# A change to a kernel

A Trainium2 kernel in raw Bass. Each change is traced through the code before it is run; then its result is given, and at the end why.

## The inputs

From the reference program:

~~~python
D_MODEL = 2048
BATCH = 1
SEQ = 256
DEPTH = 1
HEAD_DIM = 128
MIX_WIDTH = D_MODEL
N_HEADS_DIFF = MIX_WIDTH // (2 * HEAD_DIM)
N_HEADS_DIL = MIX_WIDTH // (2 * HEAD_DIM)
DIFF_QK_DIM = HEAD_DIM // 2
DIFF_WIDTH = N_HEADS_DIFF * HEAD_DIM
DIL_WIDTH = N_HEADS_DIL * HEAD_DIM
IN_COLS = 3 * DIFF_WIDTH + 3 * DIL_WIDTH
D_FF = 4 * D_MODEL
DILATION_CONFIGS = ((128, 1), (512, 4), (2048, 16))
BLOCK = 128
ROPE_THETA = 10000.0
LN_EPS = 1e-5
SUBLN_EPS = 1e-5
NEG = -1e30
DEEPNORM_ALPHA = (2.0 * DEPTH) ** 0.25
DEEPNORM_BETA = (8.0 * DEPTH) ** -0.25
kernel_name = "hymba_diffattn_dilated_sqrelu_deepnorm"
_drawn_inputs = setup_inputs
def setup_inputs(seed: int = 0) -> dict:
    key = jax.random.key(seed)
    ks = jax.random.split(key, 16)
    f32 = jnp.float32
    x = jax.random.normal(ks[0], (BATCH, SEQ, D_MODEL), f32)
    w_in = jax.random.normal(ks[1], (DEPTH, D_MODEL, IN_COLS), f32) * D_MODEL ** -0.5
    col_scale = jnp.concatenate([
        jnp.ones((2 * DIFF_WIDTH,), f32), jnp.full((DIFF_WIDTH,), DEEPNORM_BETA, f32),
        jnp.ones((2 * DIL_WIDTH,), f32), jnp.full((DIL_WIDTH,), DEEPNORM_BETA, f32)])
    w_in = w_in * col_scale
    lambda_q1 = 0.1 * jax.random.normal(ks[2], (DEPTH, DIFF_QK_DIM), f32)
    lambda_k1 = 0.1 * jax.random.normal(ks[3], (DEPTH, DIFF_QK_DIM), f32)
    lambda_q2 = 0.1 * jax.random.normal(ks[4], (DEPTH, DIFF_QK_DIM), f32)
    lambda_k2 = 0.1 * jax.random.normal(ks[5], (DEPTH, DIFF_QK_DIM), f32)
    subln_g = 1.0 + 0.02 * jax.random.normal(ks[6], (DEPTH, HEAD_DIM), f32)
    w_out = jax.random.normal(ks[7], (DEPTH, MIX_WIDTH, D_MODEL), f32) * (MIX_WIDTH ** -0.5 * DEEPNORM_BETA)
    ln1_g = 1.0 + 0.02 * jax.random.normal(ks[8], (DEPTH, D_MODEL), f32)
    ln1_b = 0.02 * jax.random.normal(ks[9], (DEPTH, D_MODEL), f32)
    w_ff1 = jax.random.normal(ks[10], (DEPTH, D_MODEL, D_FF), f32) * (D_MODEL ** -0.5 * DEEPNORM_BETA)
    w_ff2 = jax.random.normal(ks[11], (DEPTH, D_FF, D_MODEL), f32) * (D_FF ** -0.5 * DEEPNORM_BETA)
    ln2_g = 1.0 + 0.02 * jax.random.normal(ks[12], (DEPTH, D_MODEL), f32)
    ln2_b = 0.02 * jax.random.normal(ks[13], (DEPTH, D_MODEL), f32)
    return {"x": x, "w_in": w_in, "lambda_q1": lambda_q1, "lambda_k1": lambda_k1,
            "lambda_q2": lambda_q2, "lambda_k2": lambda_k2, "subln_g": subln_g,
            "w_out": w_out, "ln1_g": ln1_g, "ln1_b": ln1_b, "w_ff1": w_ff1,
            "w_ff2": w_ff2, "ln2_g": ln2_g, "ln2_b": ln2_b}
def setup_inputs(seed=0):
    import zlib
    import numpy as np
    out = dict(_drawn_inputs(seed))
    spreads = {}
    factors = {'lambda_k2': 6.302,
     'subln_g': 22.287,
     'ln1_g': 7.801,
     'ln1_b': 7.542,
     'ln2_g': 8.483,
     'ln2_b': 8.076}
    for name, (base, spread) in spreads.items():
        noise = np.random.default_rng([zlib.crc32(name.encode()), seed]).standard_normal(out[name].shape)
        drawn = base * np.exp(spread * noise) if base else spread * noise
        out[name] = __import__('jax').numpy.asarray(drawn.astype(out[name].dtype))
    for name, factor in factors.items():
        out[name] = (out[name] * factor).astype(out[name].dtype)
    return out
~~~

## The kernel

This version passes the check below. Parts that the changes do not touch are left out, as marked.

~~~python
import concourse.bass as bass
import numpy as np
from concourse import mybir
P = 128
F32 = mybir.dt.float32
F32R = mybir.dt.float32r
ALU = mybir.AluOpType
ACT = mybir.ActivationFunctionType
AX = mybir.AxisListType
SEQ, D_MODEL, D_FF, HEAD_DIM = 256, 2048, 8192, 128
TT = SEQ // P
HEADS = D_MODEL // HEAD_DIM
# ... lines 13 to 16 left out
NC = 512
CHUNKS = D_MODEL // NC
CHUNKS_FF = D_FF // NC
KU = 2
SLOTS = 4
UPH = KT // KU
GROUPS = 4
PER_GROUP = HEADS // GROUPS
IN_CHUNKS = 3 * GROUPS
U_OUT = UPH * IN_CHUNKS
U_FF1 = U_OUT + UPH * CHUNKS
TPC = NC // P
# ... lines 29 to 43 left out
IN_PLAN = []
# ... lines 45 to 47 left out
IN_UNITS = [(c, k) for c, (which, group, half) in enumerate(IN_PLAN)
            for k in range(UPH if which == 2 else KT // KQ)]
CHUNK_END = [max(u for u, (c, k) in enumerate(IN_UNITS) if c == i) for i in range(len(IN_PLAN))]
ROPE_CHUNK = [i for i, (which, group, half) in enumerate(IN_PLAN) if which < 2]
VALUE_CHUNK = [i for i, (which, group, half) in enumerate(IN_PLAN) if which == 2]
# ... lines 53 to 79 stand in the diff
TAIL = 3
LAST_PIECES = [(0, slice(0, 1024)), (0, slice(1024, 2048)), (1, slice(0, 512)),
               (1, slice(512, 1024)), (1, slice(1024, 1536)), (1, slice(1536, 1792)),
               (1, slice(1792, 2048))]
LAMBDA_INIT = 0.8 - 0.6
EPS = 1e-5
ALPHA = 2.0 ** 0.25
# ... lines 87 to 96 left out
def constant_table():
    table = np.zeros((P, T_COLS), np.float32)
    table[:, T_ID:T_ID + P] = np.eye(P, dtype=np.float32)
    for at, dim in ((T_ROPE_A, HALF_DIM), (T_ROPE_B, HEAD_DIM)):
# ... lines 101 to 104 left out
        for n, whole in enumerate((np.concatenate([cos, cos], 1), np.concatenate([-sin, sin], 1))):
# ... lines 106 to 108 left out
    count = np.zeros((SEQ, SEQ))
    for window, dilation in DILATION_CONFIGS:
        count += causal & ((t - u) % dilation == 0) & (t - u <= window)
    for at, added in ((T_MASK_A, np.where(causal, 0.0, NEG)),
                      (T_MASK_B, np.where(count > 0, np.log(np.maximum(count, 1)), NEG))):
# ... lines 114 to 118 left out
def hybrid_layer(nc, x, x_turned, w_in, lq1, lk1, lq2, lk2, subln_g, w_out, ln1_g, ln1_b, w_ff1, w_ff2,
                 ln2_g, ln2_b, table, out):
    base = -(-nc.sbuf_base // 64) * 64
    KB = 1024
    def at(name, shape, dtype, offset):
        return nc.alloc_sbuf_tensor_at(name, shape, dtype, offset=base + offset)
    w_raw = at("w_raw", [P, SLOTS, KU * NC], F32, 0)
# ... lines 126 to 132 stand in the diff
    x1T = at("x1T", [P, KT, 2, SEQ], F32R, X0)
    x1T_hi, x1T_lo = x1T[:, :, 0, :], x1T[:, :, 1, :]
    H0 = X0 + 32 * KB
    hid = at("hid", [P, 96 * KB // 4], F32R, H0)
    zeros = at("zeros", [P, P], F32, H0)
# ... lines 138 to 152 left out
    qT = at("qT", [P, 2, PER_GROUP, SEQ], F32, X0)
    kT = at("kT", [P, 2, PER_GROUP, SEQ], F32, X0 + 8 * KB)
    v_sb = at("v_sb", [P, TT, NC], F32, X0 + 16 * KB)
# ... lines 156 to 171 stand in the diff
    squares = at("squares", [P, TT, P], F32, A0 + 22 * KB)
    def part(first, n):
        return small[:, first:first + n]
    neg_max, row_sum = part(0, 4), part(4, 4)
    inv_sums = [part(8, 4), part(100, 4)]
# ... lines 177 to 182 left out
    stats = part(48, TT * CHUNKS * 6)
# ... lines 184 to 189 left out
    low_ps, high_ps = bank("low_ps", 0, 2 * TT), bank("high_ps", 4, 2 * TT)
# ... lines 191 to 196 left out
    def sem(name):
        sems[name] = nc.alloc_semaphore(name)
        return sems[name]
# ... lines 200 to 204 left out
    w_rounded, w_split, w_used = sem("w_rounded"), sem("w_split"), sem("w_used")
# ... lines 206 to 210 left out
    powers_ready, zeroed = sem("powers_ready"), sem("zeroed")
    y1_loaded, x_rounded, x_split = sem("y1_loaded"), sem("x_rounded"), sem("x_split")
    turned, turn_rounded, turn_split = sem("turned"), sem("turn_rounded"), sem("turn_split")
    proj_done, v_copied = sem("proj_done"), sem("v_copied")
    rope_terms, roped = sem("rope_terms"), sem("roped")
    low_copied, qk_summed, rotated = sem("low_copied"), sem("qk_summed"), sem("rotated")
    scores_done, masked, max_found = sem("scores_done"), sem("masked"), sem("max_found")
    exp_done, sum_inverted = sem("exp_done"), sem("sum_inverted")
    diff_scaled, combined = sem("diff_scaled"), sem("combined")
    probs_turned, probsT_copied = sem("probs_turned"), sem("probsT_copied")
    pv_done, squared = sem("pv_done"), sem("squared")
    mean_ready, root_ready, scale_ready = sem("mean_ready"), sem("root_ready"), sem("scale_ready")
    o_ready, o_turned = sem("o_ready"), sem("o_turned")
    mix_rounded, mix_split = sem("mix_rounded"), sem("mix_split")
    out_done, y1_summed, y1_stats = sem("out_done"), sem("y1_summed"), sem("y1_stats")
    moments, var_ready, std_ready = sem("moments"), sem("var_ready"), sem("std_ready")
    centred, x1_ready = sem("centred"), sem("x1_ready")
# ... lines 228 to 239 stand in the diff
    out_d = out.rearrange("b (t p) d -> p (b t) d", p=P)
    def by_unit(w):
        return w.rearrange("l (u k p) (c n) -> p (l u) k c n", k=KU, p=P, n=NC)
    w_qk_d = w_in.rearrange("l (u k p) (c n) -> p (l u) k c n", k=KQ, p=P, n=2 * P)
    w_in_d, w_out_d, w_ff1_d = by_unit(w_in), by_unit(w_out), by_unit(w_ff1)
    w_ff2_d = w_ff2.rearrange("l (t p) (h n) -> p (l t) h n", p=P, n=HALF)
    def ff1_raw(n):
        u = U_FF1 + n
        return (n % SLOTS, u // SLOTS) if n < FF1_PART else ((n + 2) % SLOTS, u // SLOTS)
# ... lines 249 to 270 stand in the diff
        g, part = i // 3, i % 3
        return 6 * (g // 2) + 2 * part + g % 2
    def load_chunk_unit(sp, w, u, row, chunk, slot, back=SLOTS):
        if u >= SLOTS:
            sp.wait_ge(w_split, u - (back - 1))
        dst = w_raw[:, slot, :].rearrange("p (k n) -> p k n", k=KU)
        sp.dma_start(dst, w[:, row, :, chunk, :]).then_inc(w_loaded[slot], 16)
    def load_in_unit(sp, u):
        c, k = IN_UNITS[u]
        which, group, half = IN_PLAN[c]
# ... lines 281 to 285 left out
        sp.dma_start(w_raw[:, u % SLOTS, :].rearrange("p (k n) -> p k n", k=KQ),
                     w_qk_d[:, k, :, 2 * chunk + half, :]).then_inc(w_loaded[u % SLOTS], 16)
    def sync_program(sp):
# ... lines 289 to 305 left out
        sp.wait_ge(w_used, U_OUT + OUT_END[1])
# ... lines 307 to 316 left out
        for q in range(PART_END):
            load_pair(sp, q)
        for i in range(*FF_PARTS[1]):
            for k in range(UPH):
                load_late_unit(sp, i, k)
# ... lines 322 to 329 stand in the diff
        for i, (tt, cols) in enumerate(LAST_PIECES):
            sp.wait_ge(y2_ready, i + 1)
            sp.dma_start(out_d[:, tt, cols], y1[:, tt, cols]).then_inc(stored, 16)
        sp.wait_ge(stored, 16 * len(LAST_PIECES))
# ... lines 334 to 340 stand in the diff
        sp.dma_start(w_raw[:, slot, :].rearrange("p (k n) -> p k n", k=KU),
                     w_ff1_d[:, k, :, i, :]).then_inc(w_loaded[slot], 16)
    def load_pair(sp, q):
        p, t = PAIRS[q]
        part, half = PASSES[p]
        first = q - (PART_END if part else 0)
        if first < 2:
# ... lines 348 to 357 stand in the diff
    def tensor_program(pe):
        def warm_up(count):
            for _ in range(count):
                pe.matmul(proj_ps[1][:, 0, 0:P], zeros[:, :], zeros[:, :], start=True, stop=True)
        def transpose_piece(i):
# ... lines 363 to 366 left out
            for t in range(TPC):
                k = c * TPC + t
                ins = pe.transpose(piece_ps[i % 4][:, t * P:(t + 1) * P],
                                   y1[:, tt, k * P:(k + 1) * P], ident_t[:, :])
            ins.then_inc(turned, 1)
        def half_products(k, home, left_hi, left_lo, acc, cols, kts, tt):
            right_hi, right_lo, slot = home
            toks = slice(tt * P, (tt + 1) * P)
            for kk in range(KU):
                t = KU * k + kk
                hi, lo = left_hi(t), left_lo(t)
# ... lines 378 to 382 left out
                ins = pe.matmul(acc[:, tt, 0:cols], lo[:, toks], right_hi[:, slot, w],
                                start=False, stop=(t == kts - 1))
            return ins
        def products(u, k, left_hi, left_lo, acc, cols, kts, free=None, tok_done=None, tts=(0, 1),
# ... lines 387 to 391 left out
            for tt in tts:
# ... lines 393 to 395 left out
                ins = half_products(k, home or (w_hi, w_lo, slot), left_hi, left_lo, acc, cols,
# ... lines 397 to 401 left out
        def tok_by_tok(unit, first, count, inside=None):
# ... lines 403 to 407 left out
        def score(h):
# ... lines 409 to 413 left out
            for m in range(maps_of(h)):
                rows = slice(m * width, (m + 1) * width)
                for tt in range(TT):
                    ins = pe.matmul(scores_ps[:, m, keys_of(tt)],
# ... lines 418 to 478 left out
        def first_unit(k):
            for kk in range(KU):
# ... lines 481 to 491 left out
                for tt in range(TT):
                    ins = pe.matmul(proj_ps[0][:, tt, :], xT_hi[:, t, tt * P:(tt + 1) * P],
# ... lines 494 to 535 left out
        after = {(1, UPH - 4): 0, (1, UPH - 2): 1}
        tok_by_tok(lambda k, tts: out_unit(UPH * (CHUNKS - 1) + k, tts), UPH - BY_TOK, BY_TOK,
                   {when: lambda i=i: transpose_piece(i) for when, i in after.items()})
        def first_ff1_unit(k, tts=(0, 1)):
            def free(tt):
                pe.wait_ge(y1_summed, TT * (CHUNKS - 2) + tt + 1)
            for tt in tts:
                pe.wait_ge(turn_split, PIECES.index((tt, KU * k // TPC)) + 1)
            products(U_FF1 + k, k, lambda t: x1T_hi[:, t, :], lambda t: x1T_lo[:, t, :], acc_ps, NC,
                     KT, free, ff1_done, tts, home=(side_hi, side_lo, k) if k < SLOTS else None)
        def turn_hidden():
            pe.wait_ge(hid_squared, 1)
            dst = scores_ps.rearrange("p b n -> p (b n)")
            for t in range(TPC):
                for tt in range(TT):
                    ins = pe.transpose(dst[:, t * SEQ + tt * P:t * SEQ + (tt + 1) * P],
                                       relu[:, tt, t * P:(t + 1) * P], ident_t[:, :])
            ins.then_inc(hid_turned, 1)
        def hidden_unit(i, k, banks):
# ... lines 555 to 564 stand in the diff
            slot = k % SLOTS
            for b in (2, 3, 0, 1) if i == 1 else range(TPC):
                if k == 0 and i == 1 and b == 0:
                    pe.wait_ge(relu_done, TT)
                for kk in range(KU):
# ... lines 570 to 581 left out
                    else:
                        of_lo()
                        ins = of_hi()
            ins.then_inc(w_used, 1)
        def three(acc, c, block, right_hi, right_lo, start, stop):
            hi, lo = hid_block(c, block, False), hid_block(c, block, True)
# ... lines 588 to 659 stand in the diff
        for i in range(1, FF_PARTS[0][1]):
            for k in range(UPH):
                hidden_unit(i, k, banks_of(i))
# ... lines 663 to 666 left out
        for i in range(*FF_PARTS[1]):
            for k in range(UPH):
                hidden_unit(i, k, banks_of(i))
        for q in range(PART_END, len(PAIRS) - TAIL):
            pair_group(q)
# ... lines 672 to 678 stand in the diff
    def scalar_program(act):
        def round_unit(u, slot, lap, back=SLOTS, units=1):
            act.wait_ge(w_loaded[slot], 16 * lap)
            if u >= SLOTS:
                act.wait_ge(w_used, u - (back - 1))
            act.activation(w_hi[:, slot, :], w_raw[:, slot, :], ACT.Copy).then_inc(w_rounded, units)
        def round_spare(n, slot, lap, hi):
            act.wait_ge(w_loaded[slot], 16 * lap)
            act.activation(hi[:, n, :], w_raw[:, slot, :], ACT.Copy).then_inc(w_rounded, 1)
        def step(n):
            round_unit(n + SLOTS, n % SLOTS, n // SLOTS + 2)
        def ahead_mlp(first, k, back=SLOTS, units=1):
            round_unit(first + (k + SLOTS), k % SLOTS, first // SLOTS + (k // SLOTS + 1),
                       back=back, units=units)
# ... lines 693 to 707 left out
        def rotate(r):
            act.wait_ge(qk_summed, r + 1)
            half = P // maps_of(PER_GROUP * (r // 4)) // 2
            for first in range(0, P, 2 * half):
                for a, b in ((first, first + half), (first + half, first)):
                    ins = act.activation(qk_rot[a:a + half, :, :], qk_sum[b:b + half, :, :], ACT.Copy)
            ins.then_inc(rotated, 1)
        def exponentials(h):
            act.wait_ge(max_found, 2 * h + 2)
            for tt in range(TT):
                for m in range(maps_of(h)):
                    i = 2 * tt + m
                    ins = act.activation(probs[:, m, keys_of(tt)], scores[:, m, keys_of(tt)], ACT.Exp,
# ... lines 721 to 725 left out
        def square_sums(h):
            act.wait_ge(pv_done, h + 1)
            act.wait_ge(sum_inverted, h + 1)
            for tt in range(TT):
                ins = act.activation(squares[:, tt, :], out_ps[:, 0, tt * P:(tt + 1) * P], ACT.Square,
# ... lines 731 to 733 left out
        def scale_output(h):
            act.wait_ge(scale_ready, h + 1)
            for tt in range(TT):
                ins = act.activation(o_sb[:, tt, :], out_ps[:, 0, tt * P:(tt + 1) * P], ACT.Copy,
# ... lines 738 to 810 left out
        def relu_first(tt):
            if tt == 0:
                act.wait_ge(ff1_done, 1)
            else:
                act.wait_ge(w_used, U_FF1 + UPH)
            act.activation(relu[:, tt, :], acc_ps[:, tt, :], ACT.Relu).then_inc(relu_done, 1)
        def round_first_hidden():
            act.wait_ge(hid_turned, 1)
            act.activation(hid_part(0, False), scores_ps.rearrange("p b n -> p (b n)"),
                           ACT.Copy).then_inc(hid_rounded, 1)
# ... lines 821 to 879 stand in the diff
        relu_first(1)
        ahead_mlp(U_FF1, UPH - 1)
        for i in range(1, FF_PARTS[0][1]):
            for k in range(UPH if i < FF_PARTS[0][1] - 1 else UPH - SLOTS):
# ... lines 884 to 888 left out
            if i < FF_PARTS[0][1] - 1:
                copy_low_part(i)
        round_pair(0)
        round_pair(1)
# ... lines 893 to 900 stand in the diff
        for i in range(*FF_PARTS[1]):
            for k in range(UPH if i < FF_PARTS[1][1] - 1 else UPH - SLOTS):
                if i > FF_PARTS[1][0] and k == 1:
                    round_hidden(i - 1)
                round_late(UPH * i + k + SLOTS)
# ... lines 906 to 920 stand in the diff
            dve.tensor_tensor(w_lo[:, slot, :], w_raw[:, slot, :], w_hi[:, slot, :].bitcast(F32),
                              ALU.subtract).then_inc(w_split, units)
        def split_spare(n, u, slot, hi):
            dve.wait_ge(w_rounded, u + 1)
            dve.tensor_tensor(spare_lo[:, n, :], w_raw[:, slot, :], hi[:, n, :].bitcast(F32),
                              ALU.subtract).then_inc(w_split, 1)
        def ahead(first, k, units=1):
            split_unit(first + (k + SLOTS), k % SLOTS, units)
        def split_x(i):
            dve.wait_ge(x_rounded, i + 1)
            hi, lo = (t[:, i * KU:(i + 1) * KU, :] for t in (xT_hi, xT_lo))
            dve.tensor_tensor(lo, x_raw[:, i * KU:(i + 1) * KU, :], hi.bitcast(F32),
                              ALU.subtract).then_inc(x_split, 1)
# ... lines 934 to 943 left out
        def rope(r):
# ... lines 945 to 948 left out
            group, half = r // 4, r // 2 % 2
# ... lines 950 to 973 left out
        def combine(h):
            inv_sum = inv_sums[h % 2]
            dve.wait_ge(sum_inverted, h + 1)
            if maps_of(h) == 1:
                for tt in range(TT):
                    ins = dve.tensor_scalar(final_probs[:, keys_of(tt)], probs[:, 0, keys_of(tt)],
# ... lines 980 to 986 left out
            for tt in range(TT):
                ins = dve.scalar_tensor_tensor(
# ... lines 989 to 992 left out
        def split_mix(h):
            dve.wait_ge(mix_rounded, h + 1)
            src, hi, lo = out_ps[:, 0, SEQ:2 * SEQ], mixT_hi[:, h, :].bitcast(F32), mixT_lo[:, h, :]
# ... lines 996 to 1055 left out
        def add_residual(n, y, acc, tok_done, end, summed, tts=(0, 1)):
            if y is y1:
                dve.wait_ge(y1_loaded, 16 * UPH)
            for tt in tts:
                if tt == 0:
# ... lines 1061 to 1076 stand in the diff
                        stats[:, tt * CHUNKS * 6:(tt + 1) * CHUNKS * 6]).then_inc(moments, 1)
        def centre(norm, tt, cols, y, gb):
            dve.wait_ge(moments, TT * norm + tt + 1)
            dve.scalar_tensor_tensor(out=y[:, tt, cols], in0=y[:, tt, cols],
                                     scalar=mean_var[:, 2 * tt:2 * tt + 1], in1=gb[:, 0, cols],
                                     op0=ALU.subtract, op1=ALU.mult).then_inc(centred, 1)
        def finish_norm(norm, count, tt, cols, y, gb, ready):
            dve.wait_ge(centred, count)
            dve.wait_ge(std_ready, TT * norm + tt + 1)
            dve.scalar_tensor_tensor(out=y[:, tt, cols], in0=y[:, tt, cols],
                                     scalar=inv_std[:, tt:tt + 1], in1=gb[:, 1, cols],
                                     op0=ALU.mult, op1=ALU.add).then_inc(ready, 1)
# ... lines 1089 to 1105 left out
        def split_piece(i):
            tt, c = PIECES[i]
            dve.wait_ge(turn_rounded, i + 1)
            where = (slice(None), slice(c * TPC, (c + 1) * TPC), slice(tt * P, (tt + 1) * P))
# ... lines 1110 to 1130 left out
        ahead(U_FF1, 0, units=SLOTS + 1)
# ... lines 1132 to 1146 left out
        def square_first():
            dve.wait_ge(relu_done, TT)
            dve.tensor_tensor(relu[:, :, :], relu[:, :, :], relu[:, :, :], ALU.mult).then_inc(
                hid_squared, 1)
        def split_first_hidden():
            dve.wait_ge(hid_rounded, 1)
# ... lines 1153 to 1264 stand in the diff
            first = tt * CHUNKS * 6 + n * 6
            dve.bn_stats(stats[:, first:first + 6], y1[:, tt, n * NC:(n + 1) * NC]).then_inc(y2_stats, 1)
        def final_moments(tt, counted):
            dve.wait_ge(y2_stats, counted)
            dve.bn_aggr(mean_var[:, 2 * tt:2 * tt + 2],
                        stats[:, tt * CHUNKS * 6:(tt + 1) * CHUNKS * 6]).then_inc(moments, 1)
# ... lines 1271 to 1282 left out
        split_pair(0)
        split_pair(1)
        square_hidden(FF_PARTS[0][1] - 1)
# ... lines 1286 to 1299 stand in the diff
            for k in range(UPH if i < FF_PARTS[1][1] - 1 else UPH - SLOTS):
                if i > FF_PARTS[1][0] and k == 1:
                    split_hidden(i - 1)
                split_late(UPH * i + k + SLOTS)
# ... lines 1304 to 1329 stand in the diff
            pieces = [cols for t, cols in LAST_PIECES if t == tt]
            if tt == 0:
                add_tail(0, 0, 2, 2, 1)
# ... lines 1333 to 1414 left out
~~~

## The check

Each version is built for the chip and then run in the instruction-level simulator with its race detector on. The run must end, and the outputs must be finite and agree with the reference within bounds. A version can fail by a data race, a semaphore race, a deadlock, NaN or inf, wrong values, a read of memory that it has not written, or a refusal by the build. The simulator fills memory that was never written with NaN and refuses most reads of bytes that still belong to an earlier tile. The race detector takes semaphore waits and drains, with what follows from them, as order. Queue order serves between TensorE's matmuls and transposes, except in the row-tile case below; on another engine it does not order a compute instruction's write after an earlier compute instruction's read, whatever the distance. It also counts as data races, when nothing orders them, two engines on one PSUM bank and 32-partition quadrant, reads included; two matmuls from different row tiles of one tiling mode into one bank and quadrant; and two Pool instructions in which different Q7 cores both read or both write the same 16 partitions, the cores being counted from each operand's start partition. A wait on an engine's compute instruction covers its earlier compute instructions. Most reads of SBUF or PSUM bytes last written under another tensor's name are refused, padding included.

## Change 1, to the kernel above

~~~diff
--- before.py
+++ after.py
@@ -53,27 +53,14 @@
 ROPE_AFTER = [CHUNK_END[i] for i in ROPE_CHUNK]
 VALUES_AFTER = [CHUNK_END[i] for i in VALUE_CHUNK]
 FF_PARTS = ((0, 7), (7, 16))
-FAST_CHUNKS = range(1, CHUNKS_FF - 1)
-BLOCKS = [11 if c in FAST_CHUNKS else 8 for c in range(CHUNKS_FF)]
-HID_AT = [2 * sum(BLOCKS[FF_PARTS[c >= FF_PARTS[0][1]][0]:c]) for c in range(CHUNKS_FF)]
+HID_AT = [2 * 2 * TPC * (c - (0 if c < FF_PARTS[0][1] else FF_PARTS[0][1])) for c in range(CHUNKS_FF)]
 HALF = D_MODEL // 2
 FF1_PART = UPH * FF_PARTS[0][1]
-def is_fast(t):
-    return t % TPC == 2 and t // TPC in FAST_CHUNKS
-def pass_order(part, half):
-    tiles = [t for c in range(*FF_PARTS[part]) for t in (TPC * c, TPC * c + 2)]
-    fast, plain = [t for t in tiles if is_fast(t)], [t for t in tiles if not is_fast(t)]
-    order = []
-    for i, t in enumerate(fast):
-        order += [plain[i], t] if (part, half) == (1, 0) else [t, plain[i]]
-    return order + plain[len(fast):]
 PASSES = [(part, half) for part in range(2) for half in range(2)]
-PAIRS = [(p, t) for p, (part, half) in enumerate(PASSES) for t in pass_order(part, half)]
+PAIRS = [(p, t) for p, (part, half) in enumerate(PASSES)
+         for t in range(TPC * FF_PARTS[part][0], TPC * FF_PARTS[part][1], 2)]
 PASS_START = [min(q for q, (of, t) in enumerate(PAIRS) if of == p) for p in range(len(PASSES))]
 PASS_END = [max(q for q, (of, t) in enumerate(PAIRS) if of == p) + 1 for p in range(len(PASSES))]
-NTH = [sum(is_fast(t) == is_fast(PAIRS[q][1]) for p, t in PAIRS[:q]) for q in range(len(PAIRS))]
-FAST_END = [sum(is_fast(t) for p, t in PAIRS[:end]) for end in PASS_END]
-PLAIN_END = [end - fast for end, fast in zip(PASS_END, FAST_END)]
 PART_END = PASS_END[1]
 PAIR_SLOT = [q % 3 if q < PART_END else (1, 0, 2)[(q - PART_END) % 3] for q in range(len(PAIRS))]
 PAIR_LAP = [PAIR_SLOT[:q].count(PAIR_SLOT[q]) + 1 for q in range(len(PAIRS))]
@@ -126,7 +113,7 @@
     w_hi = at("w_hi", [P, SLOTS, KU * NC], F32R, 16 * KB)
     w_lo = at("w_lo", [P, SLOTS, KU * NC], F32R, 32 * KB)
     relu = at("relu", [P, TT, NC], F32, 48 * KB)
-    hidden = at("hidden", [P, 11, P], F32, 48 * KB)
+    hidden = at("hidden", [P, 2 * TPC, P], F32, 48 * KB)
     small = at("small", [P, 256], F32, 53 * KB + 512)
     ident_t = at("ident_t", [P, P], F32, 54 * KB + 512)
     X0 = 55 * KB
@@ -156,16 +143,8 @@
     probs = at("probs", [P, 2, KEYS], F32, X0 + 20 * KB)
     x_raw = at("x_raw", [P, KT, SEQ], F32, A0 + 24 * KB)
     y1 = at("y1", [P, TT, D_MODEL], F32, A0 + 24 * KB)
-    E0 = H0 + 120 * KB
-    sum_raw = at("sum_raw", [P, 4 * NC], F32, E0)
-    sum_lo = at("sum_lo", [P, 4 * NC], F32R, E0)
-    sum_hi = at("sum_hi", [P, 4 * NC], F32R, H0 + 96 * KB)
-    own_hi = [at("own_hi0", [P, 3 * NC], F32R, H0 + 74 * KB), at("own_hi1", [P, 3 * NC], F32R, X0)]
-    own_lo = [at("own_lo0", [P, 3 * NC], F32R, H0 + 80 * KB),
-              at("own_lo1", [P, 3 * NC], F32R, X0 + 6 * KB)]
     more_raw = [at("more_raw0", [P, 4 * NC], F32, H0 + 86 * KB),
                 at("more_raw1", [P, 4 * NC], F32, X0 + 12 * KB)]
-    mid = at("mid", [P, 2, NC], F32, E0 + 8 * KB)
     final_probs = at("final_probs", [P, KEYS], F32, 48 * KB)
     probsT = at("probsT", [P, KEYS], F32, 48 * KB + 1536)
     o_sb = at("o_sb", [P, TT, P], F32, 48 * KB + 3072)
@@ -228,12 +207,8 @@
     ff1_done, relu_done, hid_squared = sem("ff1_done"), sem("relu_done"), sem("hid_squared")
     hid_copied, hid_summed = sem("hid_copied"), sem("hid_summed")
     hid_turned, hid_rounded, hid_split = sem("hid_turned"), sem("hid_rounded"), sem("hid_split")
-    hid_powered, hid_formed = sem("hid_powered"), sem("hid_formed")
     pair_loaded = [sem(f"pair_loaded{s}") for s in range(3)]
     plain_rounded, plain_split, plain_used = sem("plain_rounded"), sem("plain_split"), sem("plain_used")
-    fast_summed, fast_rounded = sem("fast_summed"), sem("fast_rounded")
-    fast_split, fast_used = sem("fast_split"), sem("fast_used")
-    first_copied, mid_made, low_drained = sem("first_copied"), sem("mid_made"), sem("low_drained")
     y2_summed, tail_done, tail_summed = sem("y2_summed"), sem("tail_done"), sem("tail_summed")
     y2_stats, y2_ready, stored = sem("y2_stats"), sem("y2_ready"), sem("stored")
     x_d = x.rearrange("b (t p) d -> p (b t) d", p=P)
@@ -249,22 +224,22 @@
     def banks_of(i):
         return low_ps if i % 2 else high_ps
     def hid_block(c, b, low):
-        first = (HID_AT[c] + (BLOCKS[c] if low else 0) + b) * P
+        first = (HID_AT[c] + (2 * TPC if low else 0) + b) * P
         return hid[:, first:first + P]
     def hid_part(c, low):
-        first = (HID_AT[c] + (BLOCKS[c] if low else 0)) * P
-        return hid[:, first:first + BLOCKS[c] * P]
+        first = (HID_AT[c] + (2 * TPC if low else 0)) * P
+        return hid[:, first:first + 2 * TPC * P]
     def pair_raw(q):
         s = PAIR_SLOT[q]
         if s == 2:
             return more_raw[PASSES[PAIRS[q][0]][0]][:, :]
         return w_raw[:, 2 * s:2 * s + 2, :].rearrange("p s n -> p (s n)")
-    def plain_home(n):
-        if n == PLAIN_END[-1] - 1:
-            return sum_hi[:, :], sum_lo[:, :]
-        where = slice(2 * (n % 2), 2 * (n % 2) + 2)
+    def plain_home(q):
+        where = slice(2 * (q % 2), 2 * (q % 2) + 2)
         return (w_hi[:, where, :].rearrange("p s n -> p (s n)"),
                 w_lo[:, where, :].rearrange("p s n -> p (s n)"))
+    def sums_of(p):
+        return high_ps if p in (1, 2) else low_ps
     def maps_of(h):
         return 2 if h < N_DIFF else 1
     def in_chunk(i):
@@ -322,8 +297,7 @@
         for q in range(PART_END, len(PAIRS)):
             load_pair(sp, q)
             if q == PASS_START[3] + 12:
-                sp.wait_ge(fast_used, 3 * (FAST_END[2] + 2))
-                sp.wait_ge(plain_used, PLAIN_END[2] + 2)
+                sp.wait_ge(plain_used, PASS_END[2] + 2)
                 for n, v in enumerate((ln2_g, ln2_b)):
                     sp.dma_start(ln2_gb[:, n, :], v.partition_broadcast(P).rearrange(
                         "p l d -> p (l d)")).then_inc(gb2_loaded, 16)
@@ -334,7 +308,7 @@
     def load_late_unit(sp, i, k):
         n = UPH * i + k
         if n < FF1_PART + SLOTS:
-            sp.wait_ge(plain_split, PLAIN_END[1] - (2 if n < FF1_PART + 2 else 0))
+            sp.wait_ge(plain_split, PART_END - (1 if n < FF1_PART + 2 else 0))
         else:
             sp.wait_ge(w_split, U_FF1 + n - (SLOTS - 1))
         slot = ff1_raw(n)[0]
@@ -348,10 +322,8 @@
             sp.wait_ge(w_split, U_FF1 + UPH * FF_PARTS[part][1] - 2 + 2 * first)
         elif first == 2:
             sp.wait_ge(w_used, U_FF1 + (UPH * CHUNKS_FF if part else UPH))
-        elif is_fast(PAIRS[q - 3][1]):
-            sp.wait_ge(fast_split, 3 * (NTH[q - 3] + 1))
         else:
-            sp.wait_ge(plain_split, NTH[q - 3] + 1)
+            sp.wait_ge(plain_split, q - 2)
         for n in range(2):
             sp.dma_start(pair_raw(q)[:, n * HALF:(n + 1) * HALF],
                          w_ff2_d[:, t + n, half, :]).then_inc(pair_loaded[PAIR_SLOT[q]], 16)
@@ -555,10 +527,8 @@
             if k == 0 and i > 1:
                 if i == 2:
                     pe.wait_ge(hid_split, 1)
-                elif i == FF_PARTS[1][0]:
-                    pe.wait_ge(low_drained, 2)
-                elif i == FF_PARTS[1][0] + 1:
-                    pe.wait_ge(y2_summed, TT * 2)
+                elif i < FF_PARTS[1][0] + 2 and i >= FF_PARTS[1][0]:
+                    pe.wait_ge(y2_summed, TT * (i - FF_PARTS[1][0] + 1))
                 else:
                     pe.wait_ge(hid_summed, i - 2)
             pe.wait_ge(w_split, UPH * i + (U_FF1 + k + 1))
@@ -588,72 +558,33 @@
             pe.matmul(acc, hi, right_hi, start=start, stop=False)
             pe.matmul(acc, hi, right_lo, start=False, stop=False)
             return pe.matmul(acc, lo, right_hi, start=False, stop=stop)
-        def high_free(p):
+        def sums_free(p):
             if p in (0, 2):
-                pe.wait_ge(hid_summed, FF_PARTS[p // 2][1] - (1 if p == 0 else 2))
+                pe.wait_ge(hid_summed, FF_PARTS[p // 2][1] - 2)
+            elif p == 1:
+                pe.wait_ge(hid_summed, FF_PARTS[0][1] - 1)
             else:
-                pe.wait_ge(y2_summed, TT * p)
-        def low_free(p):
-            if p in (0, 2):
-                pe.wait_ge(hid_summed, FF_PARTS[p // 2][1] - (2 if p == 0 else 1))
-            else:
-                pe.wait_ge(low_drained, p)
-        def fast_group(q):
-            p, t = PAIRS[q]
-            part, half = PASSES[p]
-            c, g = t // TPC, NTH[q]
-            first, last = g == (FAST_END[p - 1] if p else 0), g == FAST_END[p] - 1
-            opens = q == PASS_START[p]
-            def of_sum(n):
-                cols = slice(n * NC, (n + 1) * NC)
-                return sum_hi[:, cols], sum_lo[:, cols]
-            def of_own(n):
-                cols = slice(n * NC, (n + 1) * NC)
-                return own_hi[part][:, cols], own_lo[part][:, cols]
-            if half == 0:
-                pe.wait_ge(hid_split, c + 1)
-            if first:
-                low_free(p)
-            pe.wait_ge(fast_split, 3 * g + 1)
-            three(low_ps[:, 1, :], c, 9, *of_sum(0), first, last)
-            three(low_ps[:, 2, :], c, 8, *of_sum(1), first, last).then_inc(fast_used, 1)
-            pe.wait_ge(fast_split, 3 * g + 2)
-            three(low_ps[:, 3, :], c, 10, *of_sum(2), first, last)
-            pe.wait_ge(fast_split, 3 * g + 3)
-            three(low_ps[:, 0, :], c, 4, *of_own(0), first, last)
-            if opens:
-                high_free(p)
-            three(high_ps[:, 3, :], c, 7, *of_sum(3), opens, False).then_inc(fast_used, 1)
-            three(high_ps[:, 0, :], c, 5, *of_own(1), opens, False)
-            three(high_ps[:, 1, :], c, 6, *of_own(2), opens, False).then_inc(fast_used, 1)
+                pe.wait_ge(hid_summed, CHUNKS_FF - 1)
         def plain_products(q, n, tt, half, opens, last):
             p, t = PAIRS[q]
             c, b = t // TPC, 2 * (t % TPC)
-            hi, lo = plain_home(NTH[q])
+            hi, lo = plain_home(q)
             cols = slice(n * HALF + half * NC, n * HALF + (half + 1) * NC)
-            return three(high_ps[:, 2 * tt + half, :], c, b + 2 * n + tt, hi[:, cols], lo[:, cols],
+            return three(sums_of(p)[:, 2 * tt + half, :], c, b + 2 * n + tt, hi[:, cols], lo[:, cols],
                          opens, last)
-        def plain_group(q):
+        def pair_group(q):
             p, t = PAIRS[q]
-            begun = q > PASS_START[p]
             if PASSES[p][1] == 0:
                 pe.wait_ge(hid_split, t // TPC + 1)
-            if not begun:
-                high_free(p)
-            pe.wait_ge(plain_split, NTH[q] + 1)
+            if q == PASS_START[p]:
+                sums_free(p)
+            pe.wait_ge(plain_split, q + 1)
             for n in range(2):
                 for tt in range(TT):
                     for half in range(2):
-                        fresh = not begun or (NTH[q] == (PLAIN_END[p - 1] if p else 0)
-                                              and (tt, half) == (1, 0))
-                        ins = plain_products(q, n, tt, half, fresh and n == 0,
+                        ins = plain_products(q, n, tt, half, q == PASS_START[p] and n == 0,
                                              q == PASS_END[p] - 1 and n == 1)
             ins.then_inc(plain_used, 1)
-        def pair_group(q):
-            if is_fast(PAIRS[q][1]):
-                fast_group(q)
-            else:
-                plain_group(q)
         after = {(0, 0): 2, (0, 2): 3, (0, 5): 4, (1, 0): 5, (1, 1): 6, (1, 3): 7}
         tok_by_tok(first_ff1_unit, 0, UPH,
                    {when: lambda i=i: transpose_piece(i) for when, i in after.items()})
@@ -672,7 +603,7 @@
         for tt in range(TT):
             for half in range(2):
                 for q in range(len(PAIRS) - TAIL, len(PAIRS)):
-                    pe.wait_ge(plain_split, NTH[q] + 1)
+                    pe.wait_ge(plain_split, q + 1)
                     for n in range(2):
                         ins = plain_products(q, n, tt, half, False, q == len(PAIRS) - 1 and n == 1)
                 ins.then_inc(tail_done, 1)
@@ -821,59 +752,29 @@
         def copy_low_part(i):
             act.wait_ge(w_used, UPH * i + (U_FF1 + UPH))
             act.wait_ge(hid_split, i)
-            act.activation(hidden[:, 0:2 * TPC, :].rearrange("p (k h) t -> p k (h t)", h=TT),
+            act.activation(hidden[:, :, :].rearrange("p (k h) t -> p k (h t)", h=TT),
                            banks_of(i)[:, :, SEQ:2 * SEQ], ACT.Copy).then_inc(hid_copied, 1)
         def round_hidden(i):
             act.wait_ge(hid_squared, i + 1)
-            act.activation(hid_part(i, False), hidden[:, 0:BLOCKS[i], :].rearrange("p b t -> p (b t)"),
+            act.activation(hid_part(i, False), hidden[:, :, :].rearrange("p b t -> p (b t)"),
                            ACT.Copy).then_inc(hid_rounded, 1)
         def round_late(n):
             slot, lap = ff1_raw(n)
             act.wait_ge(w_loaded[slot], 16 * lap)
             if n < FF1_PART + SLOTS:
-                act.wait_ge(plain_used, PLAIN_END[1] - (1 if n < FF1_PART + 2 else 0))
+                act.wait_ge(plain_used, PART_END - (1 if n < FF1_PART + 2 else 0))
             else:
                 act.wait_ge(w_used, U_FF1 + n - (SLOTS - 1))
             act.activation(w_hi[:, n % SLOTS, :], w_raw[:, slot, :], ACT.Copy).then_inc(w_rounded, 1)
-        def round_plain(q):
-            n = NTH[q]
+        def round_pair(q):
             part = PASSES[PAIRS[q][0]][0]
-            first = n - (PLAIN_END[1] if part else 0)
+            first = q - (PART_END if part else 0)
             act.wait_ge(pair_loaded[PAIR_SLOT[q]], 32 * PAIR_LAP[q])
-            if n == PLAIN_END[-1] - 1:
-                act.wait_ge(fast_used, 3 * FAST_END[-1] - 1)
-            elif first < 2:
+            if first < 2:
                 act.wait_ge(w_used, U_FF1 + UPH * FF_PARTS[part][1] - 2 + 2 * first)
             else:
-                act.wait_ge(plain_used, n - 1)
-            act.activation(plain_home(n)[0], pair_raw(q), ACT.Copy).then_inc(plain_rounded, 1)
-        def round_sums(q):
-            g = NTH[q]
-            act.wait_ge(fast_summed, 3 * g + 1)
-            act.activation(sum_hi[:, 0:2 * NC], sum_raw[:, 0:2 * NC], ACT.Copy).then_inc(fast_rounded, 1)
-            act.wait_ge(fast_summed, 3 * g + 3)
-            act.activation(sum_hi[:, 2 * NC:4 * NC], sum_raw[:, 2 * NC:4 * NC], ACT.Copy).then_inc(
-                fast_rounded, 1)
-        def round_own(q):
-            g, part = NTH[q], PASSES[PAIRS[q][0]][0]
-            act.wait_ge(pair_loaded[PAIR_SLOT[q]], 32 * PAIR_LAP[q])
-            if part and g == FAST_END[1]:
-                act.wait_ge(w_used, U_FF1 + UPH * CHUNKS_FF)
-            elif g:
-                act.wait_ge(fast_used, 3 * g)
-            act.activation(own_hi[part][:, :], pair_raw(q)[:, NC:4 * NC], ACT.Copy).then_inc(
-                fast_rounded, 1)
-        def round_pair(q):
-            if is_fast(PAIRS[q][1]):
-                round_sums(q)
-                round_own(q)
-            else:
-                round_plain(q)
-        def copy_first(p):
-            act.wait_ge(fast_used, 3 * FAST_END[p])
-            if p:
-                act.wait_ge(low_drained, p)
-            act.activation(mid[:, 0, :], low_ps[:, 0, :], ACT.Copy).then_inc(first_copied, 1)
+                act.wait_ge(plain_used, q - 1)
+            act.activation(plain_home(q)[0], pair_raw(q), ACT.Copy).then_inc(plain_rounded, 1)
         relu_first(0)
         for k in range(SLOTS, UPH - 1):
             ahead_mlp(U_FF1, k)
@@ -893,8 +794,6 @@
         copy_low_part(FF_PARTS[0][1] - 1)
         round_hidden(FF_PARTS[0][1] - 1)
         for q in range(2, PART_END):
-            if q in (PASS_END[0] - 1, PASS_END[1] - 1):
-                copy_first(PAIRS[q][0])
             round_pair(q)
         for n in range(FF1_PART, FF1_PART + SLOTS):
             round_late(n)
@@ -906,15 +805,11 @@
             if i < FF_PARTS[1][1] - 1:
                 copy_low_part(i)
         round_pair(PART_END)
-        round_sums(PART_END + 1)
+        round_pair(PART_END + 1)
         copy_low_part(FF_PARTS[1][1] - 1)
-        round_own(PART_END + 1)
         round_hidden(FF_PARTS[1][1] - 1)
         for q in range(PART_END + 2, len(PAIRS)):
-            if q == PASS_END[2] - 1:
-                copy_first(2)
             round_pair(q)
-        copy_first(3)
     def vector_program(dve):
         def split_unit(u, slot, units=1):
             dve.wait_ge(w_rounded, u + 1)
@@ -1061,16 +956,15 @@
                     dve.wait_ge(tok_done, n + 1)
                 else:
                     dve.wait_ge(w_used, end)
-                cols = slice(n * NC, (n + 1) * NC) if isinstance(n, int) else bass.ds(n * NC, NC)
+                cols = slice(n * NC, (n + 1) * NC)
                 dve.scalar_tensor_tensor(out=y[:, tt, cols], in0=y[:, tt, cols], scalar=ALPHA,
                                          in1=acc[:, tt, :], op0=ALU.mult,
                                          op1=ALU.add).then_inc(summed, 1)
         def tok_stats(n, tt, y, summed, stat_done):
             dve.wait_ge(summed, TT * n + tt + 1)
-            cols = slice(n * NC, (n + 1) * NC) if isinstance(n, int) else bass.ds(n * NC, NC)
+            cols = slice(n * NC, (n + 1) * NC)
             first = tt * CHUNKS * 6 + n * 6
-            where = slice(first, first + 6) if isinstance(n, int) else bass.ds(first, 6)
-            dve.bn_stats(stats[:, where], y[:, tt, cols]).then_inc(stat_done, 1)
+            dve.bn_stats(stats[:, first:first + 6], y[:, tt, cols]).then_inc(stat_done, 1)
         def tok_moments(tt, stat_done):
             dve.wait_ge(stat_done, TT * (CHUNKS - 1) + tt + 1)
             dve.bn_aggr(mean_var[:, 2 * tt:2 * tt + 2],
@@ -1153,112 +1047,40 @@
             dve.tensor_tensor(hid_part(0, True), scores_ps.rearrange("p b n -> p (b n)"),
                               hid_part(0, False).bitcast(F32), ALU.subtract).then_inc(hid_split, 1)
         def square_hidden(i):
-            whole = hidden[:, 0:2 * TPC, :].rearrange("p (k h) t -> p k (h t)", h=TT)
-            fast = i in FAST_CHUNKS
+            whole = hidden[:, :, :].rearrange("p (k h) t -> p k (h t)", h=TT)
             dve.wait_ge(hid_copied, i)
             dve.tensor_tensor(whole, banks_of(i)[:, :, 0:SEQ], whole, ALU.add).then_inc(hid_summed, 1)
             dve.wait_ge(hid_summed, i)
             dve.scalar_tensor_tensor(out=whole, in0=whole, scalar=0.0, in1=whole, op0=ALU.max,
-                                     op1=ALU.mult).then_inc(hid_powered if fast else hid_squared, 1)
-            if not fast:
-                return
-            f = FAST_CHUNKS.index(i)
-            dve.wait_ge(hid_powered, f + 1)
-            dve.tensor_tensor(hidden[:, 8:10, :], hidden[:, 5:6, :].to_broadcast([P, 2, P]),
-                              hidden[:, 4:8:3, :], ALU.subtract).then_inc(hid_formed, 1)
-            dve.wait_ge(hid_formed, 2 * f + 1)
-            dve.tensor_tensor(hidden[:, 10, :], hidden[:, 4, :], hidden[:, 9, :],
-                              ALU.subtract).then_inc(hid_formed, 1)
-            dve.wait_ge(hid_formed, 2 * f + 2)
-            dve.tensor_tensor(hidden[:, 5, :], hidden[:, 6, :], hidden[:, 10, :],
-                              ALU.subtract).then_inc(hid_squared, 1)
+                                     op1=ALU.mult).then_inc(hid_squared, 1)
         def split_hidden(i):
             dve.wait_ge(hid_rounded, i + 1)
-            dve.tensor_tensor(hid_part(i, True), hidden[:, 0:BLOCKS[i], :].rearrange("p b t -> p (b t)"),
+            dve.tensor_tensor(hid_part(i, True), hidden[:, :, :].rearrange("p b t -> p (b t)"),
                               hid_part(i, False).bitcast(F32), ALU.subtract).then_inc(hid_split, 1)
         def split_late(n):
             dve.wait_ge(w_rounded, U_FF1 + n + 1)
             slot = n % SLOTS
             dve.tensor_tensor(w_lo[:, slot, :], w_raw[:, ff1_raw(n)[0], :], w_hi[:, slot, :].bitcast(F32),
                               ALU.subtract).then_inc(w_split, 1)
-        def split_plain(q):
-            n = NTH[q]
-            hi, lo = plain_home(n)
-            dve.wait_ge(plain_rounded, n + 1)
+        def split_pair(q):
+            hi, lo = plain_home(q)
+            dve.wait_ge(plain_rounded, q + 1)
             dve.tensor_tensor(lo, pair_raw(q), hi.bitcast(F32), ALU.subtract).then_inc(plain_split, 1)
-        def sum_pair(q):
-            g, raw = NTH[q], pair_raw(q)
-            dve.wait_ge(pair_loaded[PAIR_SLOT[q]], 32 * PAIR_LAP[q])
-            if g:
-                dve.wait_ge(fast_used, 3 * g - 2)
-            dve.tensor_tensor(sum_raw[:, 0:2 * NC].rearrange("p (b n) -> p b n", b=2),
-                              raw[:, NC:3 * NC].rearrange("p (b n) -> p b n", b=2),
-                              raw[:, 0:NC].unsqueeze(1).to_broadcast([P, 2, NC]),
-                              ALU.add).then_inc(fast_summed, 1)
-            dve.wait_ge(fast_summed, 3 * g + 1)
-            if g:
-                dve.wait_ge(fast_used, 3 * g - 1)
-            dve.tensor_tensor(sum_raw[:, 2 * NC:3 * NC], sum_raw[:, 0:NC], raw[:, 2 * NC:3 * NC],
-                              ALU.add).then_inc(fast_summed, 1)
-            dve.wait_ge(fast_summed, 3 * g + 2)
-            dve.tensor_tensor(sum_raw[:, 3 * NC:4 * NC], sum_raw[:, 2 * NC:3 * NC],
-                              raw[:, 3 * NC:4 * NC], ALU.add).then_inc(fast_summed, 1)
-        def split_sums(q):
-            g = NTH[q]
-            for n in range(2):
-                cols = slice(2 * n * NC, 2 * (n + 1) * NC)
-                dve.wait_ge(fast_rounded, 3 * g + n + 1)
-                dve.tensor_tensor(sum_lo[:, cols], sum_raw[:, cols], sum_hi[:, cols].bitcast(F32),
-                                  ALU.subtract).then_inc(fast_split, 1)
-        def split_own(q):
-            g, part = NTH[q], PASSES[PAIRS[q][0]][0]
-            dve.wait_ge(fast_rounded, 3 * g + 3)
-            dve.tensor_tensor(own_lo[part][:, :], pair_raw(q)[:, NC:4 * NC],
-                              own_hi[part][:, :].bitcast(F32), ALU.subtract).then_inc(fast_split, 1)
-        def split_pair(q):
-            if is_fast(PAIRS[q][1]):
-                sum_pair(q)
-                split_sums(q)
-                split_own(q)
-            else:
-                split_plain(q)
-        def drain_low(p):
+        def add_pass(p):
             part, half = PASSES[p]
-            front = slice(half * HALF, half * HALF + NC)
-            back = slice(half * HALF + NC, (half + 1) * HALF)
-            alpha = 1.0 if part else ALPHA
-            dve.wait_ge(first_copied, p + 1)
-            dve.tensor_tensor(mid[:, 1, :], low_ps[:, 3, :], mid[:, 0, :], ALU.subtract).then_inc(
-                mid_made, 1)
-            dve.scalar_tensor_tensor(out=y1[:, 0, back], in0=y1[:, 0, back], scalar=alpha,
-                                     in1=low_ps[:, 0, :], op0=ALU.mult, op1=ALU.add)
-            dve.wait_ge(mid_made, 4 * p + 1)
-            dve.tensor_tensor(mid[:, 0, :], low_ps[:, 2, :], mid[:, 1, :], ALU.add).then_inc(mid_made, 1)
-            dve.tensor_tensor(mid[:, 1, :], low_ps[:, 1, :], mid[:, 1, :], ALU.add).then_inc(mid_made, 1)
-            dve.wait_ge(mid_made, 4 * p + 2)
-            dve.scalar_tensor_tensor(out=y1[:, 1, back], in0=y1[:, 1, back], scalar=alpha,
-                                     in1=mid[:, 0, :], op0=ALU.mult, op1=ALU.subtract)
-            dve.wait_ge(mid_made, 4 * p + 3)
-            dve.scalar_tensor_tensor(out=y1[:, :, front], in0=y1[:, :, front], scalar=alpha,
-                                     in1=mid[:, 1, :].unsqueeze(1).to_broadcast([P, TT, NC]),
-                                     op0=ALU.mult, op1=ALU.add).then_inc(mid_made, 1)
-            dve.wait_ge(mid_made, 4 * p + 4)
-            dve.tensor_tensor(y1[:, 1, front], y1[:, 1, front], low_ps[:, 2, :], ALU.add).then_inc(
-                low_drained, 1)
-        def add_high(p):
-            dve.wait_ge(low_drained, p + 1)
-            dve.wait_ge(plain_used, PLAIN_END[p])
-            cols = slice(PASSES[p][1] * HALF, (PASSES[p][1] + 1) * HALF)
+            dve.wait_ge(plain_used, PASS_END[p])
+            cols = slice(half * HALF, (half + 1) * HALF)
             for tt in range(TT):
-                dve.tensor_tensor(y1[:, tt, cols].rearrange("p (b n) -> p b n", b=2),
-                                  y1[:, tt, cols].rearrange("p (b n) -> p b n", b=2),
-                                  high_ps[:, 2 * tt:2 * tt + 2, :], ALU.add).then_inc(y2_summed, 1)
+                mine = y1[:, tt, cols].rearrange("p (b n) -> p b n", b=2)
+                dve.scalar_tensor_tensor(out=mine, in0=mine, scalar=1.0 if part else ALPHA,
+                                         in1=sums_of(p)[:, 2 * tt:2 * tt + 2, :], op0=ALU.mult,
+                                         op1=ALU.add).then_inc(y2_summed, 1)
         def add_tail(tt, first, count, done, summed):
             dve.wait_ge(tail_done, done)
             cols = slice(HALF + first * NC, HALF + (first + count) * NC)
             dve.tensor_tensor(y1[:, tt, cols].rearrange("p (b n) -> p b n", b=count),
                               y1[:, tt, cols].rearrange("p (b n) -> p b n", b=count),
-                              high_ps[:, 2 * tt + first:2 * tt + first + count, :],
+                              sums_of(3)[:, 2 * tt + first:2 * tt + first + count, :],
                               ALU.add).then_inc(tail_summed, 1)
             dve.wait_ge(tail_summed, summed)
         def final_stats(tt, n):
@@ -1286,14 +1108,12 @@
         split_pair(2)
         split_hidden(FF_PARTS[0][1] - 1)
         for q in range(3, PART_END):
-            if q in (PASS_END[0] - 1, PASS_END[1] - 1):
-                drain_low(PAIRS[q][0])
             split_pair(q)
             if q == PASS_START[1]:
-                add_high(0)
+                add_pass(0)
         for n in range(FF1_PART, FF1_PART + 2):
             split_late(n)
-        add_high(1)
+        add_pass(1)
         for n in range(FF1_PART + 2, FF1_PART + SLOTS):
             split_late(n)
         for i in range(*FF_PARTS[1]):
@@ -1304,26 +1124,20 @@
             if i < FF_PARTS[1][1] - 1:
                 square_hidden(i)
         split_pair(PART_END)
-        sum_pair(PART_END + 1)
-        split_sums(PART_END + 1)
+        split_pair(PART_END + 1)
         square_hidden(FF_PARTS[1][1] - 1)
-        split_own(PART_END + 1)
         split_pair(PART_END + 2)
         split_pair(PART_END + 3)
         split_hidden(FF_PARTS[1][1] - 1)
         for q in range(PART_END + 4, len(PAIRS)):
-            if q == PASS_END[2] - 1:
-                drain_low(2)
             split_pair(q)
             if q == PASS_START[3]:
-                add_high(2)
+                add_pass(2)
             if q == PASS_START[3] + 2:
                 dve.wait_ge(y2_summed, 3 * TT)
                 for n in range(2):
                     for tt in range(TT):
                         final_stats(tt, n)
-        drain_low(3)
-        dve.wait_ge(low_drained, 4)
         dve.wait_ge(gb2_loaded, 32)
         count = len(PIECES)
         for tt in range(TT):
~~~

### Trace

1. Hunks in order.
 - Constants: `FAST_CHUNKS`, `BLOCKS`, `pass_order`, `NTH`, `FAST_END` and `PLAIN_END` go; `HID_AT` and `PAIRS` are rebuilt.
 - Buffers: `hidden` shrinks from 11 to 8 blocks; `sum_*`, `own_*` and `mid` go.
 - Semaphores: `hid_powered`, `hid_formed`, all `fast_*`, `first_copied`, `mid_made` and `low_drained` go.
 - Helpers: `hid_block`/`hid_part` offsets; `plain_home(q)` loses its special last home; `sums_of(p)` is new.
 - Sync: waits for the `ln2` load, `load_late_unit` and `load_pair`.
 - Tensor: `hidden_unit` bank waits, `sums_free`, `pair_group`, tail wait.
 - Scalar: `round_late`, `round_pair`, `copy_first` removed.
 - Vector: `square_hidden`, `split_pair`, `add_pass` for `drain_low`/`add_high`, `add_tail`, and the call order.

2. Indices. `TPC` is 4. Pass 0 takes t = 0, 2, .., 26, which is 14 pairs; pass 1 has 14, and passes 2 and 3 have 18 each. `PASS_START` = 0, 14, 28, 46; `PASS_END` = 14, 28, 46, 64; `PART_END` = 28; `len(PAIRS)` = 64. With `KT` = 2048/128 = 16, `UPH` is 8, `FF1_PART` is 56, and the hidden units number 128.

3. Space in `hid`. Each chunk takes 16 blocks of 512 bytes, or 8 KB. Part 0 ends at 56 KB and part 1 at 72 KB. `more_raw0` starts at `H0 + 86 KB`, so it is clear of both. `hidden` spans 48 to 52 KB, below `small` at 53.5 KB. The low half starts at +8 in both helpers, which matches the width of `hid_part`.

4. PSUM: does pass 0 in `low_ps` meet a live chunk? `banks_of` puts odd chunks low and even chunks high. Pass 0 waits `hid_summed` 5, meaning chunk 5 (low) was read, after its copy through `hid_copied`. Pass 1 (high) waits 6, so chunk 6 was read. Pass 2 (high) waits 14, and chunk 14 is high. Pass 3 (low) waits 15, and chunk 15 is low. All four agree.

5. Banks back to hidden units. Unit i=7 (low) waits `y2_summed` 2, which is `add_pass(0)`. Unit i=8 (high) waits 4, which is `add_pass(1)`. Unit i=9 waits `hid_summed` 7, which is chunk 7 read. `FF_PARTS[1][0] + 2` is 9, so the new branch catches 7 and 8 only. The banks are guarded by these waits.

6. Does the chunk 6 handover stall? Scalar runs `round_pair(0)`, `round_pair(1)`, `copy_low_part(6)`, `round_hidden(6)`, then pair 2. Pair 2 waits `plain_used` 1. Tensor's pair 0 needs `hid_split` 1, `hid_summed` 5 and `plain_split` 1, all available. Vector's `split_pair(2)` before `split_hidden(6)` is therefore reachable.

7. Late units. n=56 and 57 use `w_hi` slots 0 and 1 and wait `plain_used` 27, covering pair 26 (even home 0:2). n=58 and 59 wait 28, covering pair 27. Raw slots for 56 and 57 are 2 and 3, last held by pair 25; the load waits `plain_split` 27. Raw 0 and 1 held pair 27, and that load waits 28. The counts fit.

8. Entering part 1. Pair 28 goes to raw slots 2 and 3, last used by units 124 and 125; the load waits `w_split` at `U_FF1 + 126`. Its home 0:2 waits `w_used` at the same count. Pair 29 waits 128 in both. Pair 30 waits `plain_used` 29, which pair 28 supplies using chunk 7 and `hid_summed` 14. `split_pair(31)` waits on the rounding of 31, which waits `plain_used` 30; pairs 28 and 29 need only chunk 7, split already. No cycle arises with `split_hidden(15)`.

9. Middle trip, q=46. `add_pass(2)` follows `split_pair(46)` and waits `plain_used` 46. Rounding 47 waits 46, and tensor supplies that from pairs 0 to 45. `y2_summed` then reaches 6 = `3 * TT`. The `ln2` load at q=58 waits 48; `load_pair(58)` waits `plain_split` 56, which is met on the way.

10. The tail, q = 61, 62, 63. The loop `for q in range(PART_END, len(PAIRS) - TAIL): pair_group(q)` with `TAIL = 3` ends at q=60. Each `pair_group` ends with one `ins.then_inc(plain_used, 1)`, so after q=60 `plain_used` is 61. The tail increments only `tail_done`: `ins.then_inc(tail_done, 1)`. Can scalar still round all three pairs?
 - `round_pair(61)` waits `plain_used` 60: met.
 - `round_pair(62)` waits 61: met by q=60.
 - `round_pair(63)` waits `plain_used, q - 1` = 62, and no printed line brings it past 61.

11. Was this the old behaviour? The removed branch `if n == PLAIN_END[-1] - 1` waited on `fast_used` instead and put the last plain pair in `sum_hi`/`sum_lo`, a third home. The tail's three pairs were plain, so all three stayed resident with no `plain_used` from them. Now `plain_home(63)` is slots 2:4, the same as pair 61.

12. Consequence. In its first (tt=0, half=0) trip, tensor does the products of 61 and 62, then waits `pe.wait_ge(plain_split, q + 1)` = 64. Vector's `split_pair(63)` waits `plain_rounded` 64, which scalar issues only after `plain_used` 62. Tensor issues its first `tail_done` after that group. The cycle tensor, scalar, vector closes. Even without the wait, later (tt, half) trips would read pair 61's weights from slots holding pair 63. The unprinted tensor lines contain the part 0 calls; one increment per pair is fixed by the `PART_END` waits.

13. Remaining places. `add_pass` has a single PSUM input and y1 in SBUF, legal for the vector engine. Two banks are read by the one instruction; the Trainium skill states TRN2 allows several PSUM banks in one instruction. `load_pair` waits `plain_split` q-2, the split of pair q-3, matching the raw period of 3. `add_tail` reads `low_ps` through `sums_of(3)`, where the tail writes.

14. Weighing. Bank ownership, slot reuse and earlier counts hold. The certain fault is the last pair: scalar needs `plain_used` 62 while only 61 increments can occur, on every schedule. The forecast is a deadlock near the end, before any output store.

Verdict before the run: it deadlocks (chance of passing: 3 in 100).

### Result

The version deadlocked.

~~~text
DeadlockException: Deadlock detected!
simulate(): machine quiescent with 46 timeline(s) still parked — deadlock:
  core 0 I-6924: parked on SemWait { wait: SyncWait { sync_type: semaphore, id: 189, ant_name: Some("plain_split"), wait_mode: sem_ge_imm, wait_value: Some(64), wait_reg: None }, receive_overhead_ns: 29 }
  core 0 I-6943: parked on Dev
~~~

## Trying a fix

Steps 10 to 12 found it. The `plain_split` wait for 64 is the tensor tail's wait for pair 63, whose rounding asks for `plain_used` 62. The message is cut after `I-6943`. All three tail pairs must stay resident, so pair 63 needs its own third home, not merely a lower count.

~~~diff
--- before.py
+++ after.py
@@ -146,4 +146,6 @@
     more_raw = [at("more_raw0", [P, 4 * NC], F32, H0 + 86 * KB),
                 at("more_raw1", [P, 4 * NC], F32, X0 + 12 * KB)]
+    last_hi = at("last_hi", [P, 4 * NC], F32R, H0 + 96 * KB)
+    last_lo = at("last_lo", [P, 4 * NC], F32R, H0 + 120 * KB)
     final_probs = at("final_probs", [P, KEYS], F32, 48 * KB)
     probsT = at("probsT", [P, KEYS], F32, 48 * KB + 1536)
@@ -236,4 +238,6 @@
         return w_raw[:, 2 * s:2 * s + 2, :].rearrange("p s n -> p (s n)")
     def plain_home(q):
+        if q == len(PAIRS) - 1:
+            return last_hi[:, :], last_lo[:, :]
         where = slice(2 * (q % 2), 2 * (q % 2) + 2)
         return (w_hi[:, where, :].rearrange("p s n -> p (s n)"),
@@ -773,5 +777,5 @@
             if first < 2:
                 act.wait_ge(w_used, U_FF1 + UPH * FF_PARTS[part][1] - 2 + 2 * first)
-            else:
+            elif q < len(PAIRS) - 1:
                 act.wait_ge(plain_used, q - 1)
             act.activation(plain_home(q)[0], pair_raw(q), ACT.Copy).then_inc(plain_rounded, 1)
~~~

Pair 63 now rounds after its load alone, so `plain_split` can reach 64, while pairs 61 and 62 keep their homes through all four tail trips. The two 8 KB places are those of the removed `sum_hi` and `sum_lo`, which the passing kernel held through the same tail. The risk is a left-out buffer over them, or a later fault such as the smaller `ln2` wait; both seem unlikely. Chance of passing: 90 in 100.

The patched version passed the check.

The passing run confirms that the tail now ends, with values and races in order; the patched version was not run on a chip. The patch cures the fault: pair 63 is rounded without a `plain_used` that nobody gives, and each tail trip reads pairs 61, 62 and 63 from three separate homes. It adds no wait, drops one, and keeps the change whole, giving up 16 KB. The placement of Pair 63 rests on left-out lines: that no left-out buffer is in use over these bytes while pair 63 is held was a guess. The run bears that out, but it does not show that no left-out buffer shares the addresses at another time. No other printed place needs mending.

## Why change 1 failed

The rule comes from the code: `plain_used` gets one increment per `pair_group` and none in the tail, so no rounding that a tail trip waits for may ask for more than `len(PAIRS) - TAIL` = 61. Every tail trip rereads pairs 61 to 63, so three homes are needed.

Before the change, the last plain pair had `sum_hi`/`sum_lo` and waited on `fast_used`. A chip would hang as well, since the Trainium skill's page on debugging hangs lists an unsatisfiable set of semaphore waits as a cause (not run).

The trace in hindsight. Steps 10 and 12 decided it, and both hold; the run confirms the stop at the tail's first trip. Step 11 correctly named the lost third home. Recounted and agreeing: `PASS_START` 0, 14, 28, 46; `PART_END` 28; bank waits 5, 6, 14, 15; late-unit waits 27 and 28. The second fault in step 12, later trips reading pair 63 in pair 61's slots, is absent from the patched version, because pair 63 has its own buffers there. The failing run settles the deadlock only. Step 12 also leaned on unprinted tensor lines for the part 0 calls, though the `PART_END` waits support that count.

To carry over. When a change merges buffer rotations and the final items are held resident together, count the homes those items need, and compare the last producer's wait value with the increments actually issued before the consumer's tail loop.
